# A change to a kernel

A Trainium2 kernel in Tile for eight cores. Each change is traced through the code before it is run; then its result is given, and at the end why.

## The inputs

From the reference program:

~~~python
D_MODEL = 1024
BATCH = 1
SEQ = 2048
DEPTH = 1
CTX_LEN = 256
GRID_W = 64
MIX_WIDTH = D_MODEL
CONV_WIDTH = MIX_WIDTH // 2
RG_WIDTH = MIX_WIDTH - CONV_WIDTH
CONV_K = 31
CONV_PAD = (CONV_K - 1) // 2
RG_CONV_K = 4
RG_PAD_L = RG_CONV_K // 2
RG_PAD_R = RG_CONV_K - 1 - RG_PAD_L
RG_HEADS = 8
RG_HEAD_DIM = RG_WIDTH // RG_HEADS
RG_C = 8.0
FFN_DIM = ((11 * D_MODEL // 4 + 127) // 128) * 128
FFN_CONV_K = 3
N_MOD = 6
LN_EPS = 1e-5
DEEPNORM_ALPHA = (2.0 * DEPTH) ** 0.25
DEEPNORM_BETA = (8.0 * DEPTH) ** -0.25
COL_CONV_GATE = CONV_WIDTH
COL_RG_X = 2 * CONV_WIDTH
COL_RG_GATE = 2 * CONV_WIDTH + RG_WIDTH
IN_COLS = 2 * CONV_WIDTH + 2 * RG_WIDTH
kernel_name = "hybrid_conformer_rglru_dit_trunk"
~~~

The reference program's inputs, by name, type and shape, before any split over the cores:

~~~text
x: bfloat16 [1, 2048, 1024]
c: bfloat16 [1, 1024]
ctx: bfloat16 [1, 256, 1024]
c_ctx: bfloat16 [1024]
w_ada: bfloat16 [1, 1024, 6144]
b_ada: bfloat16 [1, 6144]
w_in: bfloat16 [1, 1024, 2048]
conv_w: bfloat16 [1, 31, 512]
conv_b: bfloat16 [1, 512]
conv_ln_g: bfloat16 [1, 512]
conv_ln_b: bfloat16 [1, 512]
rg_conv_w: bfloat16 [1, 4, 512]
rg_conv_b: bfloat16 [1, 512]
rg_wa: bfloat16 [1, 2, 8, 64, 64]
rg_ba: bfloat16 [1, 2, 512]
rg_wx: bfloat16 [1, 2, 8, 64, 64]
rg_bx: bfloat16 [1, 2, 512]
rg_lambda: bfloat16 [1, 2, 512]
w_out: bfloat16 [1, 1024, 1024]
ln1_g: bfloat16 [1, 1024]
ln1_b: bfloat16 [1, 1024]
ffn_up: bfloat16 [1, 1024, 5632]
ffn_dw: bfloat16 [1, 3, 3, 5632]
ffn_dw_b: bfloat16 [1, 5632]
ffn_down: bfloat16 [1, 2816, 1024]
ln2_g: bfloat16 [1, 1024]
ln2_b: bfloat16 [1, 1024]
~~~

## The kernel

This version passes the check below. Parts that the changes do not touch are left out, as marked.

~~~python
from concourse import bass, mybir
from concourse.masks import make_identity
BF = mybir.dt.bfloat16
F32 = mybir.dt.float32
A = mybir.ActivationFunctionType
O = mybir.AluOpType
E = mybir.EngineType
G = [list(range(8))]
ALPHA = 2.0 ** 0.25
EPS = 1e-5
DBG = None
def input_shard_spec():
    s8 = ("core_a", "core_b", "hbm")
    return {
        "x": (None, s8, None),
        "ctx": (None, s8, None),
        "conv_w": (None, None, s8),
        "conv_b": (None, s8),
        "rg_conv_w": (None, None, s8),
        "rg_conv_b": (None, s8),
        "rg_wa": (None, None, s8, None, None),
        "rg_ba": (None, None, s8),
# ... lines 23 to 26 left out
def kernel(tc, ins, outs):
    nc = tc.nc
    with tc.manual_schedule(engines={E.PE, E.Activation, E.DVE, E.Pool}):
        body(tc, nc, ins, outs[0])
def body(tc, nc, ins, out):
    def dbg(name, ap):
        if DBG is None:
            return
        d = nc.dram_tensor(name, list(ap.shape), ap.dtype)
        nc.sync.dma_start(out=d[tuple(slice(None) for _ in ap.shape)], in_=ap)
        DBG.append(name)
    def xchg(dst, items):
        with tc.collective(replica_groups=G, shared_outs=[dst], sems=1) as cc:
            (r,) = cc.sems
            tot = 0
            for o, i, form, pat, sizes in items:
                tot += cc.remote_dma_broadcast_einops(o, i, remote_sem=r, sizes=sizes, **{form: pat})
            cc.wait_inc(r, tot, acquire=[dst])
    def a2a(dst, o, i):
        xchg(dst, [(o, i, "rearrange", "R p S c -> S p R c", None)])
    def gather(dst, o, i):
        xchg(dst, [(o, i, "repeat", "R p f -> S p R f", None)])
    pid = nc.sync.partition_id()
    mm = nc.tensor.matmul
    with (
        tc.sbuf_pool(name="const", bufs=1) as cp,
        tc.psum_pool(name="psum", bufs=1) as pp,
    ):
        def bank(i, dt=F32, shape=None):
            return pp.tile(shape or [128, 512], dt, name=f"pb{i}", tag=f"pb{i}")
        def hold(ap):
            nc.vector.memset(ap, 0.0)
        ident = cp.tile([128, 128], BF, name="ident")
        make_identity(nc, ident[:])
        eps = cp.tile([128, 1], F32, name="eps")
        nc.vector.memset(eps[:], EPS)
        ones_bd = cp.tile([128, 128], BF, name="ones_bd")
        nc.vector.memset(ones_bd[:], 0.0)
        nc.vector.memset(ones_bd[0:64, 0:64], 1.0 / 512)
        nc.vector.memset(ones_bd[64:128, 64:128], 1.0 / 512)
        id64 = cp.tile([128, 64], BF, name="id64")
        nc.vector.tensor_tensor(id64[:], ident[:, 0:64], ident[:, 64:128], O.add)
        id32 = cp.tile([128, 32], BF, name="id32")
        nc.vector.tensor_tensor(id32[:], id64[:, 0:32], id64[:, 32:64], O.add)
        WU = cp.tile([128, 8, 704], BF, name="WU")
        DW = cp.tile([128, 6, 9, 32], BF, name="DW")
        DWB = cp.tile([128, 4, 6], F32, name="DWB")
        P3c = cp.tile([128, 32], F32, name="P3c")
        A2 = cp.tile([128, 8, 4], F32, name="A2")
        A2f = A2[:].rearrange("p r b -> p (r b)")
        LT = cp.tile([128, 2, 1024], BF, name="LT")
        LTd = cp.tile([128, 2, 512], BF, name="LTd")
        h2s = cp.tile([128, 2, 8, 128], BF, name="h2s")
        xr1 = cp.tile([128, 2, 1024], BF, name="xr1")
        A2b = cp.tile([128, 32], BF, name="A2b")
        junk = cp.tile([128, 1], F32, name="junk")
        def warm(func):
            nc.scalar.activation(junk[:], eps[:], func)
        def heat(n, bs):
            for i in range(n):
                mm(bank(bs[i % 2])[:], lhsT=ident[:], rhs=h2s[:, 0, 0:4, :], start=True, stop=True)
        with tc.sbuf_pool(name="mix", bufs=1) as mp:
            cin = mp.tile([128, 2, 8], BF, name="cin")
# ... lines 90 to 92 left out
            wadaA = mp.tile([128, 8, 256], BF, name="wadaA")
            nc.sync.dma_start(out=wadaA[:], in_=wada_src[:, :, bass.ds(pid * 256, 256)])
            PbA = mp.tile([2, 128], BF, name="PbA")
# ... lines 96 to 98 left out
            x_sb = mp.tile([128, 2, 1024], BF, name="x_sb", tag="x_sb")
# ... lines 100 to 104 left out
            ctx_sb = mp.tile([32, 1024], BF, name="ctx_sb")
            nc.scalar.dma_start(out=ctx_sb[:], in_=ins["ctx"][0])
            warm(A.Silu)
            win = [mp.tile([128, 8, 512], BF, name=f"win{i}", tag=f"win{i}") for i in range(4)]
            win_src = ins["w_in"][0].rearrange("(k p) n -> p k n", p=128)
            def load_win(i, n):
                c0 = 256 * n
                nc.sync.dma_start(
                    out=win[i][:, :, c0 : c0 + 256], in_=win_src[:, :, 512 * i + c0 : 512 * i + c0 + 256]
                )
            load_win(2, 0)
            P1 = mp.tile([40, 128], BF, name="P1")
# ... lines 117 to 124 left out
            XL = mp.tile([128, 2056], BF, name="XL")
            XC = mp.tile([128, 264], BF, name="XC")
# ... lines 127 to 130 left out
            U = mp.tile([128, 8, 158], BF, name="U")
            nc.gpsimd.memset(U[0:64, 0, 0:15], 0.0)
            nc.gpsimd.memset(U[64:128, 7, 143:158], 0.0)
            WA = mp.tile([128, 2, 128], BF, name="WA")
            nc.vector.memset(WA[:], 0.0)
            WAc = mp.tile([128, 2, 64], BF, name="WAc")
            wadaB = mp.tile([128, 8, 512], BF, name="wadaB")
            P3 = mp.tile([32, 128], BF, name="P3")
            P3a = mp.tile([4, 128], BF, name="P3a")
            P2 = mp.tile([9, 2, 352], BF, name="P2")
            PB = mp.tile([6, 128], BF, name="PB")
            nc.gpsimd.memset(PB[:], 0.0)
            def load_wadaB():
                hold(wadaB[:, 0, 0:512:256])
                for n in range(2):
                    c0 = 256 * n
                    nc.sync.dma_start(
                        out=wadaB[:, :, c0 : c0 + 256], in_=wada_src[:, :, bass.ds(2048 + c0 + pid * 512, 256)]
                    )
                nc.sync.dma_start(
                    out=P3a[:],
                    in_=ins["b_ada"][:, bass.ds(2048 + pid * 512, 512)].rearrange("o (m n) -> (o m) n", m=4),
                )
            def load_params():
                hold(P3[0:8, 0:2])
                for i, nm in enumerate(["ln1_g", "ln1_b"]):
                    nc.sync.dma_start(out=P3[8 * i : 8 * i + 8, :], in_=ins[nm][0, :].rearrange("(k p) -> k p", p=128))
                for i, nm in enumerate(["conv_ln_g", "conv_ln_b"]):
                    nc.sync.dma_start(
                        out=P3[16 + 8 * i : 24 + 8 * i, :].rearrange("r (q c) -> r q c", q=2),
                        in_=ins[nm][0, :].rearrange("(r c) -> r c", c=64).unsqueeze(1).to_broadcast([8, 2, 64]),
                    )
                nc.sync.dma_start(
                    out=P2[:],
                    in_=ins["ffn_dw"][0].rearrange("a b (g c) -> (a b) g c", g=2)[:, :, bass.ds(pid * 352, 352)],
                )
                for g in range(2):
                    b_src = ins["ffn_dw_b"]
                    nc.sync.dma_start(
                        out=PB[3 * g : 3 * g + 2, :],
                        in_=b_src[0, bass.ds(2816 * g + pid * 352, 256)].rearrange("(i c) -> i c", c=128),
                    )
                    nc.sync.dma_start(
                        out=PB[3 * g + 2 : 3 * g + 3, 0:96], in_=b_src[:, bass.ds(2816 * g + 256 + pid * 352, 96)]
                    )
            wo_src = ins["w_out"][0].rearrange("(r p) d -> p r d", p=64)
            WO = {}
            def load_wo(i, t):
                WO[i] = mp.tile([128, 4, 1024], BF, name=f"WO{i}", tag=t)
                hold(WO[i][:, 0, 0:2])
                for q in range(2):
                    nc.sync.dma_start(out=WO[i][64 * q : 64 * q + 64], in_=wo_src[:, 4 * i : 4 * i + 4, :])
            up_src = ins["ffn_up"][0].rearrange("(k p) (g n) -> p k g n", p=128, g=2)
            def load_late():
                hold(WU[:, 0, 0:704:64])
                for g in range(2):
                    for c0, n, d0 in ((0, 256, 256 * g), (256, 64, 512 + 64 * g), (320, 32, 640 + 32 * g)):
                        nc.sync.dma_start(out=WU[:, :, d0 : d0 + n], in_=up_src[:, :, g, bass.ds(pid * 352 + c0, n)])
                hold(LT[:, :, 0])
                for i, nm in enumerate(["ln1_g", "ln1_b"]):
                    nc.sync.dma_start(out=LT[:, i, :], in_=ins[nm][:, :].to_broadcast([128, 1024]))
            cc16 = mp.tile([128, 2, 8], BF, name="cc16")
            nc.scalar.activation(cc16[:], cin[:], A.Silu)
            ptb = bank(3, BF, [128, 1024])
            nc.tensor.transpose(ptb[:, 0:2], PbA[:], ident[0:2, 0:2])
            bA = mp.tile([128, 2], F32, name="bA")
            nc.vector.tensor_copy(bA[:], ptb[:, 0:2])
            a1p = bank(4)
            for m in range(2):
                for j in range(8):
# ... lines 201 to 207 left out
            a1 = mp.tile([128, 4], F32, name="a1")
            for m in range(2):
                nc.vector.tensor_scalar(a1[:, 2 * m : 2 * m + 2], a1p[:, 2 * m : 2 * m + 2], bA[:, m : m + 1], None, O.add)
            A1 = mp.tile([128, 8, 4], F32, name="A1")
            gather(A1[:], A1[:], a1[:])
# ... lines 213 to 221 left out
            A1f = A1[:].rearrange("p r (b c) -> p (r b) c", b=2)
            warm(A.Softplus)
            xT = mp.tile([128, 8, 2, 128], BF, name="xT")
            ctxT = mp.tile([128, 8, 32], BF, name="ctxT")
            for q in range(2):
                tp = bank(q, BF, [128, 8, 128])
                for k in range(8):
                    nc.tensor.transpose(tp[:, k, :], x_sb[:, q, 128 * k : 128 * k + 128], ident[:])
                for h in range(2):
                    nc.vector.tensor_copy(xT[:, :, h, 64 * q : 64 * q + 64], tp[:, :, 64 * h : 64 * h + 64])
            tpc = bank(2, BF, [128, 8, 128])
            for k in range(8):
                nc.tensor.transpose(tpc[:, k, 0:32], ctx_sb[:, 128 * k : 128 * k + 128], ident[0:32, 0:32])
            nc.vector.tensor_copy(ctxT[:], tpc[:, :, 0:32])
            hT = mp.tile([128, 8, 2, 144], BF, name="hT")
            nc.vector.tensor_scalar(A1f[:, 8:16, :], A1f[:, 8:16, :], 1.0, None, O.add)
            for k in range(8):
                o, i = hT[:, k, :, 0:128], xT[:, k]
                if k % 3 == 2:
                    nc.scalar.activation(o, i, A.Identity, scale=A1f[:, 8 + k, 0:1], bias=A1f[:, k, 0:1])
                else:
                    nc.vector.tensor_scalar(o, i, A1f[:, 8 + k, 0:1], A1f[:, k, 0:1], O.mult, O.add)
            ctm = mp.tile([128, 8, 32], BF, name="ctm")
            nc.gpsimd.tensor_tensor(ctm[:], ctxT[:], A1f[:, 8:16, 1:2].to_broadcast([128, 8, 32]), O.mult)
            for h in range(2):
                nc.gpsimd.tensor_tensor(
                    hT[:, :, h, 128:144],
                    ctm[:, :, 16 * h : 16 * h + 16],
                    A1f[:, 0:8, 1:2].to_broadcast([128, 8, 16]),
                    O.add,
                )
            for n in range(5):
                mm(bank(6 + n % 2)[:], lhsT=ident[:], rhs=x_sb[:, 0, 0:512], start=True, stop=True)
            rx = mp.tile([128, 8, 144], BF, name="rx")
            for g, (s0, n) in enumerate(((0, 3), (3, 3), (6, 2))):
                ps = bank(g)
                pv = ps[:, 0:432].rearrange("p (s c) -> p s c", s=3)
                for s in range(n):
# ... lines 260 to 271 left out
            with tc.collective(replica_groups=G, shared_outs=[XL[:], XC[:]], sems=1) as cc:
# ... lines 273 to 283 left out
                cc.wait_inc(r, tot, acquire=[XL[:], XC[:]])
            pt1 = bank(5, BF, [128, 1024])
            nc.tensor.transpose(pt1[:, 0:40], P1[:], ident[0:40, 0:40])
            P1c = mp.tile([128, 40], F32, name="P1c")
            nc.vector.tensor_copy(P1c[:], pt1[:, 0:40])
            CW = mp.tile([128, 2, 64], BF, name="CW")
            for p in range(2):
                for o in range(2):
                    sl = slice(64 * o, 64 * o + 64)
                    c = 31 + 2 * p + o
                    nc.vector.tensor_scalar(CW[sl, p, :], id64[sl, :], P1c[sl, c : c + 1], None, O.mult)
            sp = mp.tile([128, 4], F32, name="sp")
            nc.scalar.activation(sp[:, 0:1], P1c[:, 39:40], A.Softplus, scale=-1.0)
            warm(A.Tanh)
            nc.vector.tensor_scalar(sp[:, 1:2], sp[:, 0:1], -4.0, None, O.mult)
            nc.vector.tensor_scalar(sp[:, 2:3], sp[:, 0:1], 4.0, None, O.mult)
            hb2 = mp.tile([128, 2], F32, name="hb2")
            nc.vector.tensor_scalar(hb2[:], P1c[:, 37:39], 0.5, None, O.mult)
            for d in range(2):
                sl = slice(64 * d, 64 * d + 64)
                nc.vector.tensor_copy(WA[sl, :, sl], WAc[sl])
            ax = mp.tile([128, 2, 1024], BF, name="ax")
            nc.vector.tensor_scalar(ax[:], x_sb[:], ALPHA, None, O.mult)
            CD = mp.tile([128, 31, 64], BF, name="CD")
# ... lines 308 to 315 left out
            us = mp.tile([128, 8, 128], BF, name="us")
            tg = mp.tile([128, 8, 128], BF, name="tg")
            def proj_h(w, half, b, mid=None):
                ps = bank(b).rearrange("p (s c) -> p s c", s=4)
                for s in range(4):
                    if s == 2 and mid is not None:
                        mid()
                    w0 = 64 * (4 * half + s)
                    for k in range(8):
                        for h in range(2):
                            mm(
                                ps[64 * h : 64 * h + 64, s, :],
                                lhsT=win[w][:, k, w0 : w0 + 64],
                                rhs=hT[:, k, h, 0:128],
                                start=k == 0,
                                stop=k == 7,
                            )
                return ps
            def cg(half):
                ps = proj_h(1, half, 3 + half)
                nc.scalar.activation(tg[:, 4 * half : 4 * half + 4, :], ps, A.Tanh, scale=0.5)
            def cv(half, mid):
                ps = proj_h(0, half, 5 + half, mid)
                sl = slice(4 * half, 4 * half + 4)
                nc.vector.scalar_tensor_tensor(us[:, sl, :], tg[:, sl, :], 1.0, ps, O.add, O.mult)
            pgate = {}
            def gate_mm(half):
                pg = bank(5 + half).rearrange("p (s c) -> p s c", s=4)
                for s in range(4):
                    w0 = 64 * (4 * half + s)
                    for k in range(8):
                        for q in range(2):
                            mm(
                                pg[64 * q : 64 * q + 64, s, :],
                                lhsT=win[3][:, k, w0 : w0 + 64],
                                rhs=hT[:, k, :, 64 * q : 64 * q + 64],
                                start=k == 0,
                                stop=k == 7,
                            )
                pgate[half] = pg
            L = 2304
            xr = mp.tile([128, L], BF, name="xr")
            ta = mp.tile([128, L], F32, name="ta")
            av = mp.tile([128, L], F32, name="av")
            u1 = mp.tile([128, L], BF, name="u1")
            hs = mp.tile([128, L], BF, name="hs")
            chunks = [(0, 256)] + [(256 + 512 * c, 512) for c in range(4)]
            A2s, TI = {}, {}
            def rg_conv(c):
                c0, n = chunks[c]
                src, t0, T = (XC, 0, 256) if c0 == 0 else (XL, c0 - 256, 2048)
                pc = bank((0, 1, 0, 1, 0)[c])
                for p in range(2):
                    f = src[:, t0 + 2 * p : t0 + 2 * p + n]
                    e = T - t0 + 2 * p
                    b = src[:, e - n : e][:, ::-1]
                    mm(pc[0:64, 0:n], lhsT=CW[:, p, :], rhs=f, start=p == 0, stop=p == 1)
                    mm(pc[64:128, 0:n], lhsT=CW[:, p, :], rhs=b, start=p == 0, stop=p == 1)
                sl = slice(c0, c0 + n)
                nc.vector.tensor_scalar(xr[:, sl], pc[:, 0:n], P1c[:, 36:37], None, O.add)
            def rg_gates(c):
                c0, n = chunks[c]
                sl = slice(c0, c0 + n)
                pa = bank((2, 3, 2, 0, 2)[c])
                px = bank((7, 4, 7, 1, 7)[c])
                mm(pa[:, 0:n], lhsT=WA[:, 0, :], rhs=xr[:, sl], start=True, stop=True)
                mm(px[:, 0:n], lhsT=WA[:, 1, :], rhs=xr[:, sl], start=True, stop=True)
                nc.scalar.activation(ta[:, sl], pa[:, 0:n], A.Tanh, scale=0.5, bias=hb2[:, 0:1])
                ti = TI[c] = mp.tile([128, 512], BF, name="ti", bufs=3)
                nc.scalar.activation(ti[:, 0:n], px[:, 0:n], A.Tanh, scale=0.5, bias=hb2[:, 1:2])
                nc.scalar.activation(av[:, sl], ta[:, sl], A.Exp, scale=sp[:, 1:2], bias=sp[:, 1:2])
                a2 = A2s[c] = mp.tile([128, 512], F32, name="a2", bufs=2)
                nc.gpsimd.tensor_tensor(a2[:, 0:n], av[:, sl], av[:, sl], O.mult)
                nc.scalar.activation(ta[:, sl], ta[:, sl], A.Tanh, scale=sp[:, 2:3], bias=sp[:, 2:3])
            def rg_u(c):
                c0, n = chunks[c]
                sl = slice(c0, c0 + n)
                nc.vector.scalar_tensor_tensor(u1[:, sl], TI[c][:, 0:n], 1.0, xr[:, sl], O.add, O.mult)
                nc.vector.scalar_tensor_tensor(ta[:, sl], A2s[c][:, 0:n], 1.0, ta[:, sl], O.add, O.mult)
            def rg_scan(c):
                c0, n = chunks[c]
                sl = slice(c0, c0 + n)
                sq = mp.tile([128, 512], BF, name="sq", bufs=5)
                nc.scalar.activation(sq[:, 0:n], ta[:, sl], A.Sqrt, scale=0.25)
                e = nc.vector if c < 2 else nc.gpsimd
                e.tensor_tensor(u1[:, sl], u1[:, sl], sq[:, 0:n], O.mult)
                init = 0.0 if c0 == 0 else hs[:, c0 - 1 : c0]
                nc.vector.tensor_tensor_scan(hs[:, sl], av[:, sl], u1[:, sl], init, O.mult, O.add)
            cps = []
            def conv_taps(k0, k1):
                if not cps:
                    cps.extend([bank(3), bank(4)])
                for k in range(k0, k1):
                    for h in range(2):
                        for q in range(2):
                            mm(
                                cps[h][64 * q : 64 * q + 64, :],
                                lhsT=CD[64 * h : 64 * h + 64, k, :],
                                rhs=U[64 * h : 64 * h + 64, :, 64 * q + k : 64 * q + k + 64],
                                start=k == 0,
                                stop=k == 30,
                            )
            def ada2():
                pb = bank(3, BF, [128, 1024])
                nc.tensor.transpose(pb[:, 32:36], P3a[:], ident[0:4, 0:4])
                a2p = bank(6)
                for m in range(4):
                    for j in range(8):
                        mm(
                            a2p[:, m : m + 1],
                            lhsT=wadaB[:, j, 128 * m : 128 * m + 128],
                            rhs=cc16[:, 0:1, j],
                            start=j == 0,
                            stop=j == 7,
                        )
                P3b = mp.tile([128, 4], F32, name="P3b")
                nc.vector.tensor_copy(P3b[:], pb[:, 32:36])
                a2c = mp.tile([128, 4], F32, name="a2c")
                nc.vector.tensor_tensor(a2c[:], a2p[:, 0:4], P3b[:], O.add)
                gather(A2[:], A2[:], a2c[:])
            G1r = mp.tile([128, 1024], BF, name="G1r")
            G2r = cp.tile([128, 1024], BF, name="G2r")
            def bcast_row(o, c0, bs):
                for e in range(2):
                    pg = bank(bs[e])
                    for k in range(4):
                        c = c0 + 4 * e + k
                        mm(
                            pg[:, 128 * k : 128 * k + 128],
                            lhsT=A2b[:, c : c + 1].to_broadcast([128, 128]),
                            rhs=ident[:],
                            start=True,
                            stop=True,
                        )
                    nc.scalar.copy(o[:, 512 * e : 512 * e + 512], pg[:])
            def fold(e, i, j):
                e.tensor_tensor(WO[i][:, j], WO[i][:, j], G1r[:], O.mult)
            DWc = cp.tile([128, 6, 10], F32, name="DWc")
            DWn = mp.tile([128, 6], F32, name="DWn")
            dwp = []
            def dw_in():
                P2x = mp.tile([9, 2, 128], BF, name="P2x")
                nc.vector.tensor_copy(P2x[:, 0, :].rearrange("p (g c) -> p g c", g=2), P2[:, :, 256:320])
                for o in range(2):
                    nc.vector.tensor_copy(
                        P2x[:, 1, 64 * o : 64 * o + 64].rearrange("p (g c) -> p g c", g=2), P2[:, :, 320:352]
                    )
                pb = bank(7, BF, [128, 1024])
                dwp.append(pb)
                blocks = [P2[:, 0, 0:128], P2[:, 0, 128:256], P2[:, 1, 0:128], P2[:, 1, 128:256], P2x[:, 0, :], P2x[:, 1, :]]
                for b in range(6):
                    nc.tensor.transpose(pb[:, 10 * b : 10 * b + 9], blocks[b], ident[0:9, 0:9])
                nc.tensor.transpose(pb[:, 64:70], PB[:], ident[0:6, 0:6])
                nc.tensor.transpose(pb[:, 96:128], P3[:], ident[0:32, 0:32])
            def dw_out():
                pb = dwp[0]
                nc.vector.tensor_copy(DWc[:, :, 0:9], pb[:, 0:60].rearrange("p (b r) -> p b r", r=10)[:, :, 0:9])
                nc.vector.tensor_copy(DWn[:], pb[:, 64:70])
                nc.vector.tensor_copy(P3c[:], pb[:, 96:128])
            def u_halo():
                nc.vector.tensor_copy(U[64:128, :, 0:15], U[0:64, :, 128:143])
                nc.vector.tensor_copy(U[0:64, :, 143:158], U[64:128, :, 15:30])
                nc.vector.tensor_copy(U[0:64, 1:8, 0:15], U[64:128, 0:7, 128:143])
                nc.vector.tensor_copy(U[64:128, 0:7, 143:158], U[0:64, 1:8, 15:30])
            cg(0)
            cg(1)
            rg_conv(0)
            load_wadaB()
            hold(win[3][:, 0, 0:2])
            load_win(3, 0)
            rg_conv(1)
            rg_gates(0)
            cv(0, lambda: (rg_gates(1), rg_u(0)))
            rg_conv(2)
            cv(1, lambda: (rg_u(1), rg_gates(2)))
            a2a(U[:], U[:, :, 15:143], us[:])
            rg_conv(3)
            rg_u(2)
            ada2()
            gate_mm(0)
            rg_gates(3)
            u_halo()
            hold(win[3][:, 0, 256:258])
            load_win(3, 1)
            load_params()
            load_wo(2, "win2")
            load_wo(3, "win1")
            load_wo(0, "win0")
            rg_conv(4)
            conv_taps(0, 1)
            rg_gates(4)
            conv_taps(1, 4)
            rg_u(3)
            nc.vector.tensor_copy(A2b[:], A2f)
            rg_u(4)
            conv_taps(4, 16)
            bcast_row(G1r[:], 0, (0, 1))
            gate_mm(1)
            dw_in()
            conv_taps(16, 31)
            warm(A.Sqrt)
            for c in range(5):
                rg_scan(c)
            yv = mp.tile([128, 8, 2, 64], BF, name="yv")
            for h in range(2):
                nc.scalar.activation(
                    yv[:, :, h, :], cps[h][:].rearrange("p (s t) -> p s t", s=8), A.Identity, bias=P1c[:, 35:36]
                )
            YC = mp.tile([128, 8, 128], BF, name="YC")
            a2a(YC[:], YC[:], yv[:].rearrange("p s h t -> p s (h t)"))
            for j in range(2):
                fold(nc.gpsimd, 3, j)
            warm(A.Gelu_apprx_tanh)
            gate = mp.tile([128, 8, 128], BF, name="gate")
            for half in range(2):
                sl = slice(4 * half, 4 * half + 4)
                nc.scalar.activation(gate[:, sl, :], pgate[half], A.Gelu_apprx_tanh)
            ysq = mp.tile([128, 8, 128], BF, name="ysq")
            hsum = mp.tile([128, 8, 128], BF, name="hsum")
            fw = hs[:, 256:L].rearrange("p (b sh q t) -> p b sh q t", b=2, sh=8, q=2)
            bw = hs[:, 256:L][:, ::-1].rearrange("p (b sh q t) -> p b sh q t", b=2, sh=8, q=2)
            for b in range(2):
                ph = bank(b)
                for q in range(2):
                    mm(ph[64 * q : 64 * q + 64, :], lhsT=ident[:, 0:64], rhs=fw[:, b, :, q, :], start=True, stop=False)
                for q in range(2):
                    mm(ph[64 * q : 64 * q + 64, :], lhsT=ident[:, 64:128], rhs=bw[:, b, :, q, :], start=False, stop=True)
                nc.scalar.copy(hsum[:, 4 * b : 4 * b + 4, :], ph[:].rearrange("p (s c) -> p s c", s=4))
            YH = mp.tile([128, 8, 128], BF, name="YH")
            a2a(YH[:], YH[:], hsum[:])
            warm(A.Sqrt)
            for j in range(2, 4):
                fold(nc.gpsimd, 3, j)
            for j in range(4):
                fold(nc.vector, 2, j)
            nc.vector.tensor_tensor(ysq[:], YC[:], YC[:], O.mult)
            dw_out()
            load_wo(1, "win3")
            st = bank(2)
            for r in range(8):
                mm(st[:, 0:128], lhsT=ones_bd[:], rhs=YC[:, r, :], start=r == 0, stop=r == 7)
            st2 = bank(7)
            for j in range(2):
                fold(nc.vector, 0, j)
            for r in range(8):
                mm(st2[:, 0:128], lhsT=ones_bd[:], rhs=ysq[:, r, :], start=r == 0, stop=r == 7)
            yrg = mp.tile([128, 8, 128], BF, name="yrg")
            for half in range(2):
                sl = slice(4 * half, 4 * half + 4)
                nc.vector.tensor_tensor(yrg[:, sl], YH[:, sl], gate[:, sl], O.mult)
            load_late()
            t1p = [[bank(0), bank(1)], [bank(3), bank(4)]]
            for q in range(2):
                for dh in range(2):
                    mm(
                        t1p[q][dh][:],
                        lhsT=ident[:],
                        rhs=ax[:, q, 512 * dh : 512 * dh + 512],
                        start=True,
                        stop=False,
                        skip_group_check=True,
                    )
            def w_out(r, last=False):
                y = yrg if r >= 8 else ycv
                for dh in range(2):
                    for q in range(2):
                        mm(
                            t1p[q][dh][:],
                            lhsT=y[64 * q : 64 * q + 64, r % 8, :],
                            rhs=WO[r // 4][64 * q : 64 * q + 64, r % 4, 512 * dh : 512 * dh + 512],
                            start=False,
                            stop=last,
                            skip_group_check=True,
                        )
            for r in range(8, 16):
                w_out(r)
            m2 = mp.tile([128, 128], F32, name="m2")
            nc.scalar.activation(m2[:], st[:, 0:128], A.Square)
            for j in range(2, 4):
                fold(nc.vector, 0, j)
            var = mp.tile([128, 128], F32, name="var")
            nc.vector.scalar_tensor_tensor(var[:], m2[:], -1.0, st2[:, 0:128], O.mult, O.add)
            nc.scalar.activation(var[:], var[:], A.Sqrt, bias=eps[:])
            warm(A.Silu)
            rsb = mp.tile([128, 128], BF, name="rsb")
            with nc.allow_low_precision(reason="the factor multiplies a bf16 operand"):
                nc.vector.reciprocal(rsb[:], var[:])
            nm = mp.tile([128, 128], BF, name="nm")
            nc.vector.scalar_tensor_tensor(nm[:], st[:, 0:128], -1.0, rsb[:], O.mult, O.mult)
            yn = mp.tile([128, 8, 128], BF, name="yn")
            ycv = mp.tile([128, 8, 128], BF, name="ycv")
            for r0 in range(0, 8, 2):
                sl = slice(r0, r0 + 2)
                nc.vector.tensor_tensor(yn[:, sl], YC[:, sl], rsb[:].unsqueeze(1).to_broadcast([128, 2, 128]), O.mult)
                nc.vector.tensor_tensor(yn[:, sl], yn[:, sl], nm[:].unsqueeze(1).to_broadcast([128, 2, 128]), O.add)
            for r in range(8):
                nc.scalar.activation(
                    ycv[:, r, :], yn[:, r, :], A.Silu, scale=P3c[:, 16 + r : 17 + r], bias=P3c[:, 24 + r : 25 + r]
                )
            warm(A.Sqrt)
            for j in range(4):
                fold(nc.vector, 1, j)
            dbg("ycv", ycv[:])
            dbg("yrg", yrg[:])
            hg = cp.tile([128, 8], F32, name="hg")
            hb = cp.tile([128, 8], F32, name="hb")
            nc.vector.scalar_tensor_tensor(hg[:], A2f[:, 16:24], 1.0, P3c[:, 0:8], O.add, O.mult)
            nc.vector.scalar_tensor_tensor(hb[:], A2f[:, 16:24], 1.0, P3c[:, 8:16], O.add, O.mult)
            nc.vector.tensor_tensor(hb[:], hb[:], A2f[:, 8:16], O.add)
            for sg in range(4):
                for i in range(4):
                    p = 32 * ((i + sg) % 4)
                    nc.gpsimd.tensor_copy(DWB[p : p + 32, sg, :], DWn[32 * i : 32 * i + 32, :])
            for r in range(8):
                w_out(r, r == 7)
            bst = cp.tile([128, 2, 2, 6], F32, name="bst")
            mv = cp.tile([128, 2, 2], F32, name="mv")
            sd = cp.tile([128, 2, 3], F32, name="sd")
            xh = cp.tile([128, 2, 1024], BF, name="xh")
            def stats(q):
                for dh in range(2):
                    nc.vector.bn_stats(bst[:, q, dh, :], t1p[q][dh][:])
                nc.vector.bn_aggr(mv[:, q, :], bst[:, q])
                nc.scalar.activation(sd[:, q, 0:1], mv[:, q, 1:2], A.Sqrt, bias=eps[:])
            def inv(q):
                nc.vector.reciprocal(sd[:, q, 1:2], sd[:, q, 0:1])
                nc.vector.scalar_tensor_tensor(sd[:, q, 2:3], mv[:, q, 0:1], -1.0, sd[:, q, 1:2], O.mult, O.mult)
            def norm(q):
                nc.scalar.activation(xh[:, q, 512:1024], t1p[q][1][:], A.Identity, scale=sd[:, q, 1:2], bias=sd[:, q, 2:3])
                nc.vector.tensor_scalar(xh[:, q, 0:512], t1p[q][0][:], sd[:, q, 1:2], sd[:, q, 2:3], O.mult, O.add)
            def h2_out(q):
                tp = [bank((2, 6)[q] + d, BF, [128, 4, 128]) for d in ((0, 3) if q == 0 else (0, 1))]
                for k in range(8):
                    nc.tensor.transpose(tp[k // 4][:, k % 4, :], xh[:, q, 128 * k : 128 * k + 128], ident[:])
                for k in range(8):
                    o, i = h2s[:, q, k, :], tp[k // 4][:, k % 4, :]
                    if k >= 4:
                        nc.scalar.activation(o, i, A.Identity, scale=hg[:, k : k + 1], bias=hb[:, k : k + 1])
                    else:
                        nc.vector.tensor_scalar(o, i, hg[:, k : k + 1], hb[:, k : k + 1], O.mult, O.add)
            stats(0)
            inv(0)
            norm(0)
            h2_out(0)
            stats(1)
            heat(8, (0, 1))
            inv(1)
            norm(1)
            h2_out(1)
            bcast_row(G2r[:], 24, (0, 1))
        with tc.sbuf_pool(name="ffn", bufs=1) as fp:
            HH = [fp.tile([128, 8, 512], BF, name="H2", tag="H2", bufs=4) for _ in range(4)]
            order = (0, 2, 1, 3)
            H2 = {}
            def h2_gather(n):
                i = order[n]
                v = HH[n][:].rearrange("p R (k c) -> p R k c", k=8)
                H2[i] = v
                xchg(v, [(v, h2s[:, i % 2, :, 64 * (i // 2) : 64 * (i // 2) + 64], "repeat", "R p k t -> S p R k t", None)])
            h2_gather(0)
            z = [fp.tile([128, 34, 66], BF, name=f"z{b}") for b in range(5)]
            zs = fp.tile([128, 18, 66], BF, name="zs")
            for t in z:
                nc.gpsimd.memset(t[:, 0, :], 0.0)
                nc.gpsimd.memset(t[:, 33, :], 0.0)
                nc.gpsimd.memset(t[:, :, 0:1], 0.0)
                nc.gpsimd.memset(t[:, :, 65:66], 0.0)
            nc.gpsimd.memset(zs[:], 0.0)
            for n in range(1, 4):
                h2_gather(n)
            for b in range(6):
                nc.gpsimd.tensor_tensor(
                    DW[:, b],
                    id32[:].unsqueeze(1).to_broadcast([128, 9, 32]),
                    DWc[:, b, 0:9].unsqueeze(2).to_broadcast([128, 9, 32]),
                    O.mult,
                )
            nc.vector.tensor_scalar(LT[:], LT[:], ALPHA, None, O.mult)
            for q in range(2):
                nc.gpsimd.tensor_tensor(xr1[:, q], xh[:, q], LT[:, 0, :], O.mult)
                nc.gpsimd.tensor_tensor(xr1[:, q], xr1[:, q], LT[:, 1, :], O.add)
            XR = fp.tile([128, 4, 512], BF, name="XR")
            for h in range(2):
                for e in range(2):
                    nc.sync.dma_start(
                        out=XR[64 * e : 64 * e + 64, 2 * h : 2 * h + 2],
                        in_=xr1[64 * h : 64 * h + 64, :, 512 * e : 512 * e + 512],
                    )
            act = [fp.tile([128, 8, 256], BF, name=f"act{b}") for b in range(3)]
            actR = [fp.tile([128, 8, 256], BF, name=f"actR{b}") for b in range(3)]
            WD = fp.tile([128, 3, 8, 1024], BF, name="WD")
            zero = fp.tile([128, 32], BF, name="zero")
            nc.gpsimd.memset(zero[:], 0.0)
            heat(2, (3, 4))
            cnt = [0]
            def evac(o, i):
                cnt[0] += 1
                if cnt[0] % 2:
                    nc.scalar.copy(o, i)
                else:
                    nc.vector.tensor_copy(o, i)
            for n, i in enumerate(order):
                for b in range(5):
                    ps = bank((6 * n + b) % 8)
                    for k in range(8):
                        mm(
# ... lines 722 to 727 left out
                    evac(z[b][:, 1 + i : 33 : 4, 1:65], ps[:].rearrange("p (R t) -> p R t", R=8))
                ps = bank((6 * n + 5) % 8)
                for k in range(8):
                    for rg in range(2):
# ... lines 732 to 761 left out
                if n >= 2:
                    for x in range(12 * (n - 2), 12 * (n - 1)):
                        e = nc.vector if x % 3 == 0 else nc.gpsimd
                        e.tensor_tensor(WD[:, x // 8, x % 8], WD[:, x // 8, x % 8], G2r[:], O.mult)
            def tile_mm(ps, sg, i, zt, zg, db, tap, r0):
                dy, dx = divmod(tap, 3)
                p, q = 32 * ((i + sg) % 4), 32 * zg
                mm(
                    ps[sg][p : p + 32, :],
                    lhsT=DW[q : q + 32, db, tap, :],
                    rhs=zt[q : q + 32, r0 + dy : r0 + dy + 8, dx : dx + 64],
                    start=tap == 0,
                    stop=tap == 8,
                )
            def conv_block(b, b0):
                ps = [bank(b0 + i) for i in range(4)]
                for tap in range(9):
                    for sg in range(4):
                        for i in range(4):
                            tile_mm(ps, sg, i, z[b], i, b, tap, 8 * sg)
                return ps
            def conv_rest(gate, b0):
                ps = [bank(b0 + i) for i in range(4)]
                for sg in range(4):
                    p = 32 * ((3 + sg) % 4)
                    mm(ps[sg][p : p + 32, :], lhsT=zero[p : p + 32, :], rhs=z[4][p : p + 32, 0:8, 0:64], start=True, stop=True)
                for tap in range(9):
                    for sg in range(4):
                        for i in range(2):
                            tile_mm(ps, sg, i, z[4], 2 * gate + i, 4, tap, 8 * sg)
                    for sg in range(4):
                        tile_mm(ps, sg, 2, zs, 2 * (sg // 2) + gate, 5, tap, 8 * (sg % 2))
                return ps
            def gelu(pg, b, sg):
                ge = fp.tile([128, 512], BF, name="ge", bufs=6)
                nc.scalar.activation(ge[:], pg[sg][:], A.Gelu_apprx_tanh, bias=DWB[:, sg, 3 + b : 4 + b])
                return ge
            def gmul(pu, b, sg, ge):
                nc.vector.scalar_tensor_tensor(
                    act[b][:, 2 * sg : 2 * sg + 2, :].rearrange("p c t -> p (c t)"),
                    pu[sg][:],
                    DWB[:, sg, b : b + 1],
                    ge[:],
                    O.add,
                    O.mult,
                )
            warm(A.Gelu_apprx_tanh)
            for b in range(3):
                pg = conv_block(2 + b, 0) if b < 2 else conv_rest(1, 0)
                ges = [gelu(pg, b, i) for i in range(4)]
                pu = conv_block(b, 4) if b < 2 else conv_rest(0, 4)
                for i in range(4):
                    gmul(pu, b, i, ges[i])
                a2a(actR[b][:], actR[b][:], act[b][:])
            warm(A.Sqrt)
            dn = {}
            def down(i, b, first=False, last=False):
                if first:
                    dn[i] = bank(i)
                    mm(dn[i][:], lhsT=ident[:], rhs=XR[:, i], start=True, stop=False, skip_group_check=True)
                for r in range(8):
                    for e in range(2):
# ... lines 824 to 832 left out
            def finish(i, t):
                bs = fp.tile([128, 6], F32, name="bs", bufs=2)
                v2 = fp.tile([128, 8], F32, name="v2", bufs=2)
                nc.vector.bn_stats(bs[:], t)
                nc.vector.bn_aggr(v2[:, 0:2], bs[:])
                nc.vector.tensor_scalar(v2[:, 2:4], v2[:, 0:2], 0.5, None, O.mult)
                nc.vector.scalar_tensor_tensor(v2[:, 3:4], v2[:, 0:1], v2[:, 2:3], v2[:, 3:4], O.mult, O.add)
                nc.vector.tensor_copy(v2[0:64, 4:6], v2[64:128, 2:4])
                nc.vector.tensor_copy(v2[64:128, 4:6], v2[0:64, 2:4])
                nc.vector.tensor_tensor(v2[:, 4:6], v2[:, 4:6], v2[:, 2:4], O.add)
                nc.vector.scalar_tensor_tensor(v2[:, 5:6], v2[:, 4:5], v2[:, 4:5], v2[:, 5:6], O.mult, O.subtract)
                nc.scalar.activation(v2[:, 6:7], v2[:, 5:6], A.Sqrt, bias=eps[:], scale=-1.0)
                fs = fp.tile([128, 512], BF, name="fs", bufs=2)
                ft = fp.tile([128, 512], F32, name="ft", bufs=2)
                nc.vector.tensor_scalar(v2[:, 7:8], v2[:, 4:5], -1.0, None, O.mult)
                nc.vector.scalar_tensor_tensor(ft[:], t, v2[:, 7:8], LTd[:, 0], O.add, O.mult)
                nc.vector.reciprocal(v2[:, 6:7], v2[:, 6:7])
                nc.vector.scalar_tensor_tensor(fs[:], ft[:], v2[:, 6:7], LTd[:, 1], O.mult, O.add)
                FN = fp.tile([128, 8, 512], BF, name="FN", tag="H2", bufs=4)
                gather(FN[:], FN[:], fs[:])
# ... lines 853 to 866 left out
~~~

## The check

Each version is built for the chip and then run in the instruction-level simulator with its race detector on. The run must end, and the outputs must be finite and agree with the reference within bounds. A version can fail by a data race, a semaphore race, a deadlock, NaN or inf, wrong values, a read of memory that it has not written, or a refusal by the build. The simulator fills memory that was never written with NaN and refuses most reads of bytes that still belong to an earlier tile. Tile gives a tile its slot at its first write; tiles of one tag take their slots in the order in which the code first writes them, while other ready work may be reordered; a deadlock over slots is found when the kernel is built.

## Change 1, to the kernel above

~~~diff
--- before.py
+++ after.py
@@ -364,7 +364,7 @@
             def rg_conv(c):
                 c0, n = chunks[c]
                 src, t0, T = (XC, 0, 256) if c0 == 0 else (XL, c0 - 256, 2048)
-                pc = bank((0, 1, 0, 1, 0)[c])
+                pc = bank((0, 1, 0, 1, 2)[c])
                 for p in range(2):
                     f = src[:, t0 + 2 * p : t0 + 2 * p + n]
                     e = T - t0 + 2 * p
@@ -492,44 +492,44 @@
             rg_conv(3)
             rg_u(2)
             ada2()
+            rg_gates(3)
+            rg_conv(4)
             gate_mm(0)
-            rg_gates(3)
             u_halo()
+            load_wo(2, "win2")
+            load_wo(3, "win1")
             hold(win[3][:, 0, 256:258])
             load_win(3, 1)
             load_params()
-            load_wo(2, "win2")
-            load_wo(3, "win1")
             load_wo(0, "win0")
-            rg_conv(4)
             conv_taps(0, 1)
             rg_gates(4)
-            conv_taps(1, 4)
+            conv_taps(1, 8)
             rg_u(3)
             nc.vector.tensor_copy(A2b[:], A2f)
+            bcast_row(G1r[:], 0, (0, 1))
             rg_u(4)
-            conv_taps(4, 16)
-            bcast_row(G1r[:], 0, (0, 1))
+            conv_taps(8, 20)
             gate_mm(1)
             dw_in()
-            conv_taps(16, 31)
+            conv_taps(20, 31)
             warm(A.Sqrt)
             for c in range(5):
                 rg_scan(c)
-            yv = mp.tile([128, 8, 2, 64], BF, name="yv")
-            for h in range(2):
-                nc.scalar.activation(
-                    yv[:, :, h, :], cps[h][:].rearrange("p (s t) -> p s t", s=8), A.Identity, bias=P1c[:, 35:36]
-                )
-            YC = mp.tile([128, 8, 128], BF, name="YC")
-            a2a(YC[:], YC[:], yv[:].rearrange("p s h t -> p s (h t)"))
-            for j in range(2):
-                fold(nc.gpsimd, 3, j)
             warm(A.Gelu_apprx_tanh)
             gate = mp.tile([128, 8, 128], BF, name="gate")
             for half in range(2):
                 sl = slice(4 * half, 4 * half + 4)
                 nc.scalar.activation(gate[:, sl, :], pgate[half], A.Gelu_apprx_tanh)
+            yv = mp.tile([128, 8, 2, 64], BF, name="yv")
+            for h in range(2):
+                nc.scalar.activation(
+                    yv[:, :, h, :], cps[h][:].rearrange("p (s t) -> p s t", s=8), A.Identity, bias=P1c[:, 35:36]
+                )
+            YC = mp.tile([128, 8, 128], BF, name="YC")
+            a2a(YC[:], YC[:], yv[:].rearrange("p s h t -> p s (h t)"))
+            for j in range(2):
+                fold(nc.gpsimd, 3, j)
             ysq = mp.tile([128, 8, 128], BF, name="ysq")
             hsum = mp.tile([128, 8, 128], BF, name="hsum")
             fw = hs[:, 256:L].rearrange("p (b sh q t) -> p b sh q t", b=2, sh=8, q=2)
@@ -546,23 +546,29 @@
             warm(A.Sqrt)
             for j in range(2, 4):
                 fold(nc.gpsimd, 3, j)
-            for j in range(4):
+            nc.vector.tensor_tensor(ysq[:], YC[:], YC[:], O.mult)
+            for j in range(2):
                 fold(nc.vector, 2, j)
-            nc.vector.tensor_tensor(ysq[:], YC[:], YC[:], O.mult)
-            dw_out()
-            load_wo(1, "win3")
             st = bank(2)
             for r in range(8):
                 mm(st[:, 0:128], lhsT=ones_bd[:], rhs=YC[:, r, :], start=r == 0, stop=r == 7)
             st2 = bank(7)
-            for j in range(2):
-                fold(nc.vector, 0, j)
             for r in range(8):
                 mm(st2[:, 0:128], lhsT=ones_bd[:], rhs=ysq[:, r, :], start=r == 0, stop=r == 7)
+            m2 = mp.tile([128, 128], F32, name="m2")
+            nc.scalar.activation(m2[:], st[:, 0:128], A.Square)
+            var = mp.tile([128, 128], F32, name="var")
+            nc.vector.scalar_tensor_tensor(var[:], m2[:], -1.0, st2[:, 0:128], O.mult, O.add)
+            nc.scalar.activation(var[:], var[:], A.Sqrt, bias=eps[:])
+            warm(A.Silu)
+            for j in range(2, 4):
+                fold(nc.vector, 2, j)
             yrg = mp.tile([128, 8, 128], BF, name="yrg")
             for half in range(2):
                 sl = slice(4 * half, 4 * half + 4)
                 nc.vector.tensor_tensor(yrg[:, sl], YH[:, sl], gate[:, sl], O.mult)
+            dw_out()
+            load_wo(1, "win3")
             load_late()
             t1p = [[bank(0), bank(1)], [bank(3), bank(4)]]
             for q in range(2):
@@ -589,14 +595,6 @@
                         )
             for r in range(8, 16):
                 w_out(r)
-            m2 = mp.tile([128, 128], F32, name="m2")
-            nc.scalar.activation(m2[:], st[:, 0:128], A.Square)
-            for j in range(2, 4):
-                fold(nc.vector, 0, j)
-            var = mp.tile([128, 128], F32, name="var")
-            nc.vector.scalar_tensor_tensor(var[:], m2[:], -1.0, st2[:, 0:128], O.mult, O.add)
-            nc.scalar.activation(var[:], var[:], A.Sqrt, bias=eps[:])
-            warm(A.Silu)
             rsb = mp.tile([128, 128], BF, name="rsb")
             with nc.allow_low_precision(reason="the factor multiplies a bf16 operand"):
                 nc.vector.reciprocal(rsb[:], var[:])
@@ -613,8 +611,9 @@
                     ycv[:, r, :], yn[:, r, :], A.Silu, scale=P3c[:, 16 + r : 17 + r], bias=P3c[:, 24 + r : 25 + r]
                 )
             warm(A.Sqrt)
-            for j in range(4):
-                fold(nc.vector, 1, j)
+            for i in range(2):
+                for j in range(4):
+                    fold(nc.vector, i, j)
             dbg("ycv", ycv[:])
             dbg("yrg", yrg[:])
             hg = cp.tile([128, 8], F32, name="hg")
@@ -644,12 +643,12 @@
                 nc.scalar.activation(xh[:, q, 512:1024], t1p[q][1][:], A.Identity, scale=sd[:, q, 1:2], bias=sd[:, q, 2:3])
                 nc.vector.tensor_scalar(xh[:, q, 0:512], t1p[q][0][:], sd[:, q, 1:2], sd[:, q, 2:3], O.mult, O.add)
             def h2_out(q):
-                tp = [bank((2, 6)[q] + d, BF, [128, 4, 128]) for d in ((0, 3) if q == 0 else (0, 1))]
+                tp = [bank(b, BF, [128, 5, 128]) for b in ((2, 5), (6, 7))[q]]
                 for k in range(8):
-                    nc.tensor.transpose(tp[k // 4][:, k % 4, :], xh[:, q, 128 * k : 128 * k + 128], ident[:])
+                    nc.tensor.transpose(tp[k // 5][:, k % 5, :], xh[:, q, 128 * k : 128 * k + 128], ident[:])
                 for k in range(8):
-                    o, i = h2s[:, q, k, :], tp[k // 4][:, k % 4, :]
-                    if k >= 4:
+                    o, i = h2s[:, q, k, :], tp[k // 5][:, k % 5, :]
+                    if k >= 5:
                         nc.scalar.activation(o, i, A.Identity, scale=hg[:, k : k + 1], bias=hb[:, k : k + 1])
                     else:
                         nc.vector.tensor_scalar(o, i, hg[:, k : k + 1], hb[:, k : k + 1], O.mult, O.add)
@@ -662,7 +661,7 @@
             inv(1)
             norm(1)
             h2_out(1)
-            bcast_row(G2r[:], 24, (0, 1))
+            bcast_row(G2r[:], 24, (4, 5))
         with tc.sbuf_pool(name="ffn", bufs=1) as fp:
             HH = [fp.tile([128, 8, 512], BF, name="H2", tag="H2", bufs=4) for _ in range(4)]
             order = (0, 2, 1, 3)
~~~

### Trace

1. The hunks in order.
 - `rg_conv`: chunk 4's `pc` goes from bank 0 to bank 2.
 - Main sequence: `rg_gates(3)` and `rg_conv(4)` move ahead of `gate_mm(0)`. `load_wo(2/3)` move ahead of `load_win(3, 1)`. `bcast_row(G1r...)` moves ahead of `rg_u(4)`. The tap splits become 1-8, 8-20, 20-31. The `gate` activations (banks 5, 6) move ahead of `yv` and the `YC` exchange.
 - Statistics: `ysq` moves ahead of the `WO[2]` folds. `m2`, `var`, its Sqrt and `warm(A.Silu)` move up to just behind `st`/`st2` (banks 2, 7). `dw_out()` and `load_wo(1, "win3")` move below `yrg`.
 - The old `m2`/`var` block is removed. The folds of `WO[0]` join those of `WO[1]` after `ycv`.
 - `h2_out`: tiles become `[128, 5, 128]`, split at k = 5, on the same banks 2, 5 and 6, 7.
 - `bcast_row(G2r...)` goes from banks (0, 1) to (4, 5).

2. Bank 2 for `rg_conv(4)`. Tag `pb2` has one slot (`bufs=1`). Up to gates(4), its tiles in code order are `tpc`, a `rx` group, gates(0) `pa`, gates(2) `pa`, now conv(4) `pc`, then gates(4) `pa`. Does conv(4) meet a tile that is still live? gates(2) `pa` is read only by the `ta` Tanh, emitted inside `cv(1, ...)`, well earlier. gates(4) `pa` follows the DVE read `xr[:, sl], pc[:, 0:n]`, which its own matmul needs anyway. This one closes.

3. `rg_gates(3)` earlier: `pa` is bank 0 and `px` is bank 1. Bank 0 last held conv(2), bank 1 conv(3), both evacuated by DVE into `xr` before. The `a2` tag has 2 slots: gates(3) takes the one freed by `rg_u(1)`, gates(4) the one freed by `rg_u(2)`, and both calls precede on DVE. The `ti` tag has 3 slots: gates(3) needs gates(0)'s, which `rg_u(0)` freed, and gates(4) needs gates(1)'s. No cycle there.

4. Loads. `WO[2]` takes `win2`, whose weights feed only the early projections among the printed lines (part of that loop is left out). `WO[3]` takes `win1`, last read by `cg`. Sizes match: 8 x 512 and 4 x 1024 bf16 are 8192 bytes per partition each. The DVE `hold` memsets are the first writes. `gate_mm(0)` reads `win[3]` columns 0 to 255 only, while the delayed load fills 256 to 511, read by `gate_mm(1)` later. Reordering the issues changes timing only.

5. `bcast_row(G1r[:], 0, (0, 1))` now stands before `rg_u(4)`. It needs `A2b`, copied on DVE one line above, after `rg_u(3)`. Could PE wait on something DVE reaches only after PE proceeds? The copy depends on `gather(A2...)` from `ada2()`, whose PE and DVE work is already issued. Banks 0 and 1 were last gates(3) `pa`/`px`, read by ACT before the `scalar.copy`. Closed by that order.

6. `gate` before `yv`. `pgate[0]` is bank 5 and `pgate[1]` bank 6, both written by PE before `conv_taps(20, 31)`. ACT reads them after the `rg_scan` Sqrts. `yv` then reads banks 3 and 4. There are no new operands, and `win3` is free for `WO[1]` once `gate_mm(1)` finishes.

7. Bank 7 is the place to list in full, because `dw_out()` moved. Tag `pb7` has `bufs=1`. After gates(4) `px`, `dw_in()` makes `pb = bank(7, BF, [128, 1024])`, appends it to `dwp`, and PE writes it with transposes. Its only readers are the three DVE copies in `dw_out()`: `DWc[:, :, 0:9], pb[...]`, `DWn[:], pb[:, 64:70]` and `P3c[:], pb[:, 96:128]`. The next tile of the tag is `st2 = bank(7)`, first written by PE in `mm(st2[:, 0:128], lhsT=ones_bd[:], rhs=ysq[:, r, :], start=r == 0, ...)` at r = 0.

8. Before the change, DVE's order was: `ysq`, `dw_out()`, the folds, and `var` much later. So the `dwp` tile was finished on DVE before anything there waited for `st2`.

9. After the change, DVE's code order is `ysq`; folds `WO[2]` j = 0, 1; `nc.vector.scalar_tensor_tensor(var[:], m2[:], -1.0, st2[:, 0:128], O.mult, O.add)`; folds j = 2, 3; two `yrg` multiplies; then `dw_out()`. Can `st2` have its slot before `dw_out()` runs? The slot comes at first write, and the one slot is held by the `dwp` tile until all its readers are done, the last being the `P3c` copy.

10. Following the waits:
 - PE's `st2` matmul r = 0 waits for slot `pb7`.
 - Slot `pb7` waits for `dw_out()`'s copies on DVE.
 - Those copies stand behind the `var` instruction on DVE.
 - `var` waits for `st2` matmul r = 7 on PE.
 That is a cycle of two engines with no alternative slot.

11. Can the scheduler break it by hoisting `dw_out()`? Its inputs, the transposes of `dw_in()`, are ready long before. But the kernel runs under `tc.manual_schedule(engines={E.PE, E.Activation, E.DVE, E.Pool})`, and DVE and PE are both named, so their instructions stay in the written order. The Trainium skill's PSUM page also describes the ScalarE/VectorE queue as strict FIFO, so nothing overtakes at run time either. `st` in bank 2 offers no escape, since it is a different tag, and `m2` on ACT only reads `st`. The question of step 9 ends in the cycle.

12. Would the two tiles instead share the bank without waiting, giving a stale read rather than a cycle? That would need Tile to free `dwp` before its later accesses. The release depends on every accessor of the tile, and `dw_out()` is one, so the slot is withheld rather than overwritten.

13. The remaining places, briefly.
 - The folds of `WO[0]` and `WO[1]` after `ycv` still precede `w_out(r)` for r = 0..7; r = 8..15 uses `WO[2]` and `WO[3]`, folded before.
 - `P3c` is copied before the `ycv` activations in code order.
 - `h2_out`: 5 x 128 bf16 is 1280 bytes, inside a 2 KiB bank; k = 0..4 goes to tile 0, and k = 5..7 to tile 1 at indices 0 to 2.
 - `bcast_row(G2r...)`: bank 4 was `t1p[1][1]`, read by `norm(1)` before; bank 5 was `h2_out(0)`'s second tile, read by ACT earlier.

14. Weighing: the single fault is the `pb7` cycle between `st2`, `var` and `dw_out()`. It holds on every schedule that keeps DVE in code order, and the slot allocator should meet it while the kernel is built, ahead of any run-time fault. The expected outcome is a deadlock, reported at build.

Verdict before the run: it deadlocks (chance of passing: 4 in 100).

### Result

The version deadlocked.

~~~text
concourse.bass_interp.DeadlockException: Deadlock detected!
Tile pb7_1245 (needed by I-1246, InstMatmult from kernel.py::557) is waiting for a slot of tag 'pb7' (without tag= or offset=, a tile's tag is its name) of pool 'psum' (bufs=1); all of that tag's slots are held by pb7_1123.
If the tiles on a line above must be live at the same time, raise bufs= for their tag or give some of them another tag.
Core 0, ins I-1247, InstMatmult from kernel.py::557 deadlocked waiting for instruction I-1246, InstMatmult from kernel.py::557 to start in instruction I-1247
Core 0, ins I-1248, InstMatmult from kernel.py::557 deadlocked waiting for instruction I-1247, InstMatmult from kernel.py::557 to start in instruction I-1248
Core 0, ins I-1257, InstTensorScalarPtr from kernel.py::561 deadlocked waiting for instruction I-1253, InstMatmult from kernel.py::557 to complete in instruction I-1257
Core 0, ins I-1258, InstActivation from kernel.py::562 deadlocked waiting for instruction I-1257, InstTensorScalarPtr from kernel.py::561 to complete in instruction I-1258
Core 0, ins I-1259, InstActivation from kernel.py::84 deadlocked waiting for instruction I-1258, InstAc
~~~

## Trying a fix

Step 10 found it: pb7_1245 is `st2`, first written by I-1246 (line 557), pb7_1123 the `dw_in()` tile, and I-1257 (line 561) the `var` instruction. The repair must put `dw_out()` before `var` on DVE; behind `ysq` keeps the early statistics. The message is cut.

~~~diff
--- before.py
+++ after.py
@@ -548,4 +548,5 @@
                 fold(nc.gpsimd, 3, j)
             nc.vector.tensor_tensor(ysq[:], YC[:], YC[:], O.mult)
+            dw_out()
             for j in range(2):
                 fold(nc.vector, 2, j)
@@ -568,5 +569,4 @@
                 sl = slice(4 * half, 4 * half + 4)
                 nc.vector.tensor_tensor(yrg[:, sl], YH[:, sl], gate[:, sl], O.mult)
-            dw_out()
             load_wo(1, "win3")
             load_late()
~~~

The three copies of `dw_out()` wait only for transposes that PE issues before `conv_taps(20, 31)`, so they can finish and free `pb7` before DVE waits for `st2`. No tile or byte is added. The risk left is a second fault hidden by the deadlock, in the moved gates, the `h2_out` split or banks 4 and 5 of `G2r`; their previous readers all come earlier in code order, so a pass is likely. Chance of passing: 90 in 100.

The patched version passed the check.

The run confirms that moving `dw_out()` cures the fault for the check, and that the other moves pass with it; the patched version was not run on a chip. The patch gives up only the place of `dw_out()` below `yrg`: its three copies now stand ahead of all four `WO[2]` folds and of `var`. Directly before `ysq` would also be ahead of `var`. The word "must" before the run was too strong: the message also names another tag, which would take `st2` off `pb7`; that was not tried.

## Why change 1 failed

The rule has two parts. A tile of a one-slot tag gets its slot only when every accessor of the previous tile is done; the message shows the slot held by pb7_1123. That DVE keeps the written order is read from `manual_schedule(engines={E.PE, E.Activation, E.DVE, E.Pool})`, and the runs fit it. Before the change, `dw_out()` stood ahead of both `st2 = bank(7)` and `var`.

On a chip. The build stops while the instructions are being ordered, so no program exists and nothing reaches a chip.

The trace in hindsight. The forecast was right, by the true cause. Steps 7, 9 and 10 decided it.

Step 8 misorders the old code: "`ysq`, `dw_out()`, the folds". The four `WO[2]` folds came before `ysq`; after `dw_out()` came the four `WO[0]` folds, with `yrg` between the pairs.

Step 11's claim that the named engines "stay in the written order" was an inference; the reported deadlock supports it. The strict FIFO queue it cites is stated on the Trainium skill's PSUM page. Step 12's doubt is settled: the slot was withheld. Step 4 leaned on a partly left-out loop for `win2`. The change's other moves stand in the patched version, which passed, so no second fault was hidden behind the deadlock.

To carry over. When a consumer is moved earlier, or a tile's reader later, on an in-order engine, list the tag of each tile that the consumer waits for. Check that the readers on that engine of the tile whose slot is reused (the previous tile of the tag where `bufs=1`) still come before the consumer.
